# A change to a kernel

A Trainium2 kernel in raw Bass. Each change is traced through the code before it is run; then its result is given, and at the end why.

## The inputs

From the reference program:

~~~python
D_MODEL = 1024
BATCH = 1
SEQ = 512
DEPTH = 1
HEAD_DIM = 64
A_HEADS = 6
A_BRANCHES = ((128, 1), (512, 4), (2048, 16))
B_HEADS = 4
B_KEY_DIM = 32
B_VAL_DIM = 64
B_GATE_RANK = 16
B_GATE_TAU = 16.0
B_CHUNK = 16
C_HEADS = 6
C_BLOCK = 256
C_TOPK = 3
C_QCHUNK = 16
REL_BUCKETS = 32
REL_MAX_DIST = 2048
D_FF = 4 * D_MODEL
EPS = 1e-6
NEG_INF = -1e30
A_WIDTH = A_HEADS * HEAD_DIM
B_QK = B_HEADS * B_KEY_DIM
B_WIDTH = B_HEADS * B_VAL_DIM
C_WIDTH = C_HEADS * HEAD_DIM
MIX_WIDTH = A_WIDTH + B_WIDTH + C_WIDTH
IN_SIZES = (A_WIDTH, A_WIDTH, A_WIDTH, B_QK, B_QK, B_WIDTH, B_WIDTH, B_GATE_RANK, C_WIDTH, C_WIDTH, C_WIDTH)
IN_WIDTH = sum(IN_SIZES)
D_RNN = 1280
RNN_BLOCK = 64
N_RNN_BLOCKS = D_RNN // RNN_BLOCK
CONV_WIDTH = 4
LRU_C = 8.0
N_HEADS_MLA = 16
QK_NOPE = 64
QK_ROPE = 32
V_HEAD = 64
Q_LORA = 384
KV_LORA = 256
ROPE_THETA = 10000.0
Q_BLOCK = 128
D_FF_2 = 2816
FFN_CONV = 3
D_IN = D_RNN + Q_LORA + KV_LORA + QK_ROPE + 2 * D_MODEL
def setup_inputs(seed=0):
    out = dict(first_inputs(seed))
    for name, value in second_inputs(seed + 1).items():
        if name != "x":
            out[name + "_2"] = value
    return out
def setup_inputs(seed=0):
    import zlib
    import numpy as np
    out = dict(_drawn_inputs(seed))
    spreads = {}
    factors = {'norm1_w': 3.622,
     'gla_b_a': 4.137,
     'gla_norm_w': 8.0,
     'norm2_w': 3.366,
     'final_norm_w': 2.829,
     'b_ada_2': 3.409,
     'norm1_g_2': 8.0,
     'conv_b_2': 7.486,
     'b_gate_a_2': 64.0,
     'b_gate_x_2': 64.0,
     'q_norm_g_2': 8.0,
     'w_uq_2': 3.319,
     'kv_norm_g_2': 8.0,
     'norm2_g_2': 8.0,
     'ffn_conv_b_2': 33.593,
     'final_g_2': 7.708}
    for name, (base, spread) in spreads.items():
        noise = np.random.default_rng([zlib.crc32(name.encode()), seed]).standard_normal(out[name].shape)
        drawn = base * np.exp(spread * noise) if base else spread * noise
        out[name] = __import__('jax').numpy.asarray(drawn.astype(out[name].dtype))
    for name, factor in factors.items():
        out[name] = (out[name] * factor).astype(out[name].dtype)
    return out
~~~

## The kernel

This version passes the check below. Parts that the changes do not touch are left out, as marked.

~~~python
import math
from contextlib import ExitStack
import numpy as np
import concourse.bass as bass
from concourse import mybir
F32 = mybir.dt.float32
F32R = mybir.dt.float32r
I32 = mybir.dt.int32
ACT = mybir.ActivationFunctionType
ALU = mybir.AluOpType
AX_X = mybir.AxisListType.X
ds = bass.ds
P = 128
SEQ = 512
D_MODEL = 1024
KT = D_MODEL // P
TB = SEQ // P
# ... lines 18 to 20 left out
HEAD_DIM = 64
A_HEADS = C_HEADS = 6
A_BRANCHES = ((128, 1), (512, 4), (2048, 16))
B_HEADS, B_KEY, B_VAL, B_RANK, B_TAU = 4, 32, 64, 16, 16.0
REL_BUCKETS, REL_MAX_DIST = 32, 2048
A_W, C_W, B_QK, B_W = A_HEADS * HEAD_DIM, C_HEADS * HEAD_DIM, B_HEADS * B_KEY, B_HEADS * B_VAL
COL_AQ, COL_AK, COL_AV = 0, A_W, 2 * A_W
COL_B = 3 * A_W
COL_CQ = COL_B + 2 * B_QK + 2 * B_W + B_RANK
COL_CK, COL_CV = COL_CQ + C_W, COL_CQ + 2 * C_W
NB_B = 7
# ... lines 32 to 38 stand in the diff
ADA_DEEP = 4
ADA_LATE = 7
D_RNN, RNN_BLOCK, CONV_W, LRU_C = 1280, 64, 4, 8.0
RT = D_RNN // P
LOG_TERMS = tuple(range(17, 0, -2))
N_MLA, NOPE, ROPE, VH, Q_LORA, KV_LORA = 16, 64, 32, 64, 384, 256
QKD = NOPE + ROPE
# ... lines 46 to 63 left out
VEC_ROWS = []
_at = 0
for _g in VEC_GROUPS:
    VEC_ROWS.append((_at, sum(n for _, n in _g)))
# ... lines 68 to 71 left out
C_IDENT, C_STRIP = 0, P
SUM_ROWS = P // GLA_GROUP
SUM_GROUPS = SUM_ROWS // B_HEADS
C_HEADSUM = C_STRIP + SEQ
C_INVF = C_HEADSUM + 2 * SUM_ROWS - B_HEADS
C_PHASE, C_TURN, C_EPS = C_INVF + 1, C_INVF + 2, C_INVF + 3
# ... lines 78 to 91 left out
    scale = math.sqrt(HEAD_DIM)
# ... lines 93 to 101 left out
    half = ROPE // 2
# ... lines 103 to 108 left out
def repeat(eng, n, body):
    if n == 1:
        body(0)
    elif n > 1:
        with eng.Fori(0, n) as i:
            body(i)
def peeled(eng, n, body):
    body(0)
    repeat(eng, n - 1, lambda i: body(i + 1))
class Steps:
    def __init__(self, eng, sem):
        self.eng, self.sem, self.before, self.k, self.at, self.inside = eng, sem, 0, 0, 0, False
# ... lines 121 to 123 left out
        self.k, self.at, self.per, self.inside = 0, per * i, per, True
    def leave(self, rounds):
        assert self.k == self.per, (self.k, self.per)
        self.before, self.k, self.at, self.inside = self.before + self.per * rounds, 0, 0, False
    def done(self, ins):
        self.k += 1
        ins.then_inc(self.sem, 1)
        self.eng.wait_ge(self.sem, self.at + (self.before + self.k))
# ... lines 132 to 136 left out
        self.n0, self.b0, self.nb, self.ks = Phase.slots, Phase.blocks, nb, ks
        Phase.slots += nb * len(ks)
        Phase.blocks += nb * counted
    def slot(self, n):
        return (self.n0 + n) % 2
    def bank(self, b):
        return (self.b0 + b) % 2
def hybrid_stack(nc, io, out):
    Phase.slots = Phase.blocks = 0
    ctx = ExitStack()
    with ctx:
        sems = {}
        def S(name):
            if name not in sems:
                sems[name] = ctx.enter_context(nc.semaphore(name))
            return sems[name]
        top = [-(-nc.sbuf_base // 64) * 64]
        def place(name, shape, offset, dt=F32):
            return nc.alloc_sbuf_tensor_at(name, shape, dt, offset=offset)
        def size(shape):
            return 4 * int(np.prod(shape[1:]))
        def keep(name, shape, dt=F32):
# ... lines 159 to 163 left out
        actH = keep("actH", [P, KT, SEQ], F32R)
        actL_at = top[0]
        actL = keep("actL", [P, KT, SEQ], F32R)
# ... lines 167 to 171 left out
        half = keep("half", [P, TB])
# ... lines 173 to 181 left out
        T = [keep(f"T{i}", [P, SEQ]) for i in range(6)]
        R = top[0]
        END = nc.sbuf_usable_end
        ident = const[:, C_IDENT:C_IDENT + P]
        strip = const[:, C_STRIP:C_STRIP + SEQ]
        def headsum(u):
            at = C_HEADSUM + SUM_ROWS - B_HEADS * (u + 1)
            return const[:, at:at + SUM_ROWS]
        epsc = const[:, C_EPS:C_EPS + 1]
        def region(specs, start=R):
            made, at = [], start
            for name, shape, dt in specs:
                made.append(place(name, shape, at, dt))
# ... lines 195 to 209 stand in the diff
            ("wa2", [B_RANK, B_QK], F32)], R + size(bT.shape))
        UH, UL, adaacc = region([
# ... lines 212 to 231 left out
        cg, cv, act2 = region([("cg", [P, 2, SEQ], F32), ("cv", [P, 2, SEQ], F32), ("act2", [P, 2, SEQ], F32)], rest)
        yout, yrow = region([("yout", [P, 2, SEQ], F32), ("yrow", [P, TB, D_MODEL], F32)], rest)
        ps = ctx.enter_context(nc.psum_tensor("ps", [P, 8, SEQ], F32))
# ... lines 235 to 241 stand in the diff
        gOut = Phase(KT)
        gFF = [(Phase(KT, counted=False), Phase(KT, counted=False)) for _ in range(FF_GROUPS)]
# ... lines 244 to 264 left out
        s_ev = S("block_evacuated")
# ... lines 266 to 277 left out
        def landed(ph, j, i=0, per=2):
            slot = ph.slot(j)
            k = len([x for x in range(j + 1) if ph.slot(x) == slot])
            return s_raw[slot], i * (16 * loads[ph] * (per // 2)) + (slot_base[ph][slot] + 16 * loads[ph] * k)
# ... lines 282 to 301 left out
        def _(sp):
# ... lines 303 to 325 left out
            for g, names in enumerate(VEC_GROUPS):
# ... lines 327 to 329 left out
                for name, n in names:
                    if name.startswith("ffn_conv_w"):
                        src = io["ffn_conv_w_2"][int(name[-1])]
                    elif name == "conv_w_2":
                        src = io[name].rearrange("k c -> (k c)")
                    else:
                        src = io[name]
                    sp.dma_start(vrows[r:r + n, g, :], src.rearrange("(r c) -> r c", c=P)).then_inc(S("vec_loaded"), 16)
                    r += n
            for dst, src in ((onehot, io["const_onehot"]), (maskt, io["const_mask"]), (relb, io["rel_bias"]),
                             (wa2, io["gla_w_a2"])):
                sp.dma_start(dst[:], src).then_inc(S("tables_loaded"), 16)
            stream(gB, 2, 1, cols(w_in, KT, lambda i, j: COL_B + 2 * P + P * j), first=2)
            stream(gB, 2, NB_B // 2 - 2, cols(w_in, KT, lambda i, j: 2 * P * i + (COL_B + 4 * P + P * j)), first=4)
            sp.wait_ge(S("tabs_ready"), 2)
            sp.dma_start(tab_dram, tabs[:]).then_inc(S("tab_stored"), 16)
            stream(gB, 1, 1, cols(w_in, KT, lambda i, j: COL_B + P * (NB_B - 1)), first=NB_B - 1)
            sp.wait_ge(S("tab_stored"), 16)
# ... lines 348 to 350 left out
            def qk_load(c, i, j):
                slot = gQK.slot(j)
                load(gQK.n0 + c, slot, [(Wraw[slot][:], w_in[:, :, ds(P * i + bases[j], P)])])
# ... lines 354 to 391 stand in the diff
                    sp.wait_ge(S("a_logits"), 2 * TB * (p - 1))
                for e in range(2):
                    sp.dma_start(Z[:, p % 2, e, :], strip_dram[ds(2 * p + e, 1), :, :].rearrange("h p j -> (h p) j")
# ... lines 395 to 412 left out
            def ff_group(o):
                for gi in range(2):
                    for half in range(2):
                        ph = gFF[gi][half]
                        def body(q, gi=gi, half=half, ph=ph):
                            for h in range(2):
                                for j in range(2):
                                    b = 4 * q + (2 * h + j)
                                    slot = ph.slot(j)
                                    if half == 0:
                                        src = ff1[:, :, ds(P * b + (2 * KT * P * o + KT * P * gi), P)]
                                    else:
                                        src = ff2[ds(2 * o + gi, 1), :, :, ds(P * b, P)].rearrange("g p k c -> (g p) k c")
# ... lines 426 to 480 left out
            for p in range(M_PAIRS):
                slot = gHead.slot(p)
                q_even, q_odd, keys = (Wraw[slot][:, a:b, :] for a, b in ((0, QT), (QT, 2 * QT), (2 * QT, KT)))
                at = 2 * QKD * p
# ... lines 485 to 506 left out
            for t in range(TB):
                sp.wait_ge(S(f"rows_scaled{t % 2}"), t // 2 + 1)
                sp.dma_start(y_rows[:, t, :], yrow[:, t, :]).then_inc(S("stored"), 16)
            sp.wait_ge(S("stored"), 16 * TB)
        @block.gpsimd
        def _(pool):
            def low(n, slot, kts=KT):
                pool.wait_ge(s_hi, n + 1)
                nc.gpsimd.tensor_tensor(WL[slot][:, 0:kts, :], Wraw[slot][:, 0:kts, :],
                                        WH[slot][:, 0:kts, :].bitcast(F32), ALU.subtract).then_inc(s_lo, 1)
            def lows(ph, per, rounds, first=0, extra=0):
                def body(i):
                    for j in range(per):
                        low((per + extra) * i + (ph.n0 + first + j), ph.slot(first + j), ph.ks[(first + j) % len(ph.ks)])
                repeat(pool, rounds, body)
            def power(name, at=0):
                pool.wait_ge(*N(name, "mean", 1))
# ... lines 524 to 546 stand in the diff
                pool.wait_ge(S("a_recip"), TB * p + i + 1)
                nc.gpsimd.tensor_scalar(LP[:, p % 2, 0, off:off + n], LP[:, p % 2, 0, off:off + n],
# ... lines 549 to 604 left out
        def _(act):
            own = Steps(act, S("scalar_steps"))
            A = nc.scalar.activation
            def high(ph, j, n, loaded, kts=KT):
                act.wait_ge(*loaded)
                if not isinstance(n, int) or n >= 2:
                    act.wait_ge(s_mm, n - 1)
                slot = ph.slot(j)
                A(WH[slot][:, 0:kts, :], Wraw[slot][:, 0:kts, :], ACT.Copy).then_inc(s_hi, 1)
# ... lines 614 to 619 left out
            def ff_high(ph, j, o, p, at=0):
                per = FF_SLOTS
                sem, v = landed(ph, j)
# ... lines 623 to 644 left out
            for h in range(2):
                for part in range(h * X_PARTS // 2, (h + 1) * X_PARTS // 2):
                    act.wait_ge(S(f"x_loaded{part}"), 16)
# ... lines 648 to 659 left out
            act.wait_ge(s_ev, gB.b0 + NB_B)
            act.wait_ge(S("gla_zmin"), 1)
            own.done(A(T[1][:], ps[:, 2, :], ACT.Abs, bias=vec[:, VEC["gla_b_a"]:VEC["gla_b_a"] + 1]))
            own.done(A(T[1][:], T[1][:], ACT.Exp, scale=-1.0))
# ... lines 664 to 695 stand in the diff
                act.wait_ge(s_mm, gV.n0 + v + 1)
                if v >= 2:
                    act.wait_ge(S("v_turned"), v - 1)
                A(T[2 + v % 2][:], ps[:, gV.bank(v), :], ACT.Copy).then_inc(s_ev, 1)
# ... lines 700 to 712 stand in the diff
                  ).then_inc(S(pre + "_high"), 1)
            def a_exp(p, i, e):
                n, off = (i + 1) * P, i * (i + 1) // 2 * P
                act.wait_ge(S("a_logits"), 2 * TB * p + 2 * i + e + 1)
                A(LP[:, p % 2, e, off:off + n], LP[:, p % 2, e, off:off + n], ACT.Exp,
                  bias=astat[:, 0, p % 2, i, e:e + 1], scale=-1.0, accum_out=astat[:, 1, p % 2, i, e:e + 1]
                  ).then_inc(S("a_exp"), 1)
            def a_turned(p, i):
                act.wait_ge(S("a_turned"), 2 * TB * p + 2 * i + 1)
                A(PT[:, 0, 0:i + 1, i * P:(i + 1) * P],
                  ps[:, a_bank(p, i, 0), 0:(i + 1) * P].rearrange("p (k q) -> p k q", q=P), ACT.Copy
                  ).then_inc(S("a_pt0"), 1)
            def a_step(p):
                for i in range(TB):
# ... lines 727 to 736 stand in the diff
                a_step(p)
            pair_high("a", PAIRS - 1, actH)
# ... lines 739 to 754 left out
            A(nsp[:, 1, :], nsp[:, 1, :], ACT.Exp, scale=-1.0).then_inc(S("lru_exp"), 1)
# ... lines 756 to 986 left out
        def _(dve):
            own = Steps(dve, S("vector_steps"))
            V = nc.vector
            def vcol(name, k=0):
                return vec[:, VEC[name] + k:VEC[name] + k + 1]
# ... lines 992 to 1047 left out
            def low(name, k, dstL, dstH, shift):
                dve.wait_ge(*N(name, "high", k + 1))
                t = T[2 + k % 4][:]
                if shift is None:
                    V.tensor_tensor(dstL(k), t, dstH(k).bitcast(F32), ALU.subtract).then_inc(S("norm_low"), 1)
                else:
                    V.scalar_tensor_tensor(dstL(k), t, shift(k), dstH(k).bitcast(F32), ALU.add, ALU.subtract
                                           ).then_inc(S("norm_low"), 1)
# ... lines 1056 to 1058 left out
            def vectors(g, bank):
                at, n = VEC_ROWS[g]
# ... lines 1061 to 1080 left out
            dve.wait_ge(s_ev, gB.b0 + NB_B)
            own.done(V.tensor_scalar(gla_query, bT[:, 0, :], float(B_KEY ** -0.5), None, ALU.mult))
            dve.wait_ge(S("gla_z"), 1)
            V.tensor_scalar(T[0][:], ps[:, 2, :], vcol("gla_b_a"), 0.0, ALU.add, ALU.min).then_inc(S("gla_zmin"), 1)
# ... lines 1085 to 1129 stand in the diff
            dve.wait_ge(S("gla_root"), 1)
            own.done(V.reciprocal(T[0][:, 0:TB * B_HEADS], T[0][:, 0:TB * B_HEADS]))
            V.tensor_tensor(oTok[:].rearrange("p t (h v) -> p (t h) v", v=B_VAL),
                            oTok[:].rearrange("p t (h v) -> p (t h) v", v=B_VAL),
# ... lines 1134 to 1148 stand in the diff
                q = lambda t: t[:, ds(p, 1), :].rearrange("p a t -> p (a t)")
                V.tensor_tensor(q(dstL), ps[:, 7, :], q(dstH).bitcast(F32), ALU.subtract).then_inc(S(pre + "_low"), 1)
            SC_A = HEAD_DIM ** -0.5
# ... lines 1152 to 1164 left out
            def a_turned(p, i):
                dve.wait_ge(S("a_turned"), 2 * TB * p + 2 * i + 2)
                V.tensor_copy(PT[:, 1, 0:i + 1, i * P:(i + 1) * P],
                              ps[:, a_bank(p, i, 1), 0:(i + 1) * P].rearrange("p (k q) -> p k q", q=P)
                              ).then_inc(S("a_pt1"), 1)
            def a_step(p):
                if p < PAIRS:
                    dve.wait_ge(S(f"strip_loaded{p % 2}"), 32 * (p // 2 + 1))
                for i in range(TB):
# ... lines 1174 to 1181 stand in the diff
                        if p >= 1:
# ... lines 1183 to 1188 stand in the diff
                a_step(p)
            pair_low("a", PAIRS - 1, actL, actH)
            peeled(dve, KT // 2 - 1, adds(gOut, "n2"))
            adds(gOut, "n2")(KT // 2 - 1)
            dve.wait_ge(s_ev, gOut.b0 + KT)
# ... lines 1194 to 1507 left out
        def _(pe):
# ... lines 1509 to 1513 left out
            def block_product(ph, n, j, q, actin, k0, ready, evac, after=None):
                kts, last = ph.ks[q], q == len(ph.ks) - 1
                slot, bank = ph.slot(len(ph.ks) * j + q), ph.bank(j)
                pe.wait_ge(s_lo, n + 1)
                if q == 0:
                    for sem, v in evac:
                        pe.wait_ge(sem, v)
                for k in range(kts):
                    if ready is not None:
                        pe.wait_ge(*ready(k0 + k))
                    mm = three(ps[:, bank, :], WH[slot][:, k, :], WL[slot][:, k, :], actin(0, k0 + k), actin(1, k0 + k),
                               q == 0 and k == 0, last and k == kts - 1)
                    if k == kts - 1:
                        mm.then_inc(s_mm, 1)
                    if after is not None:
                        after(k)
            def free(b):
                return [(s_ev, b - 1)] if not isinstance(b, int) or b >= 2 else []
            def products(ph, per, rounds, actin, ready=None, first=0, evac=free):
                nk = len(ph.ks)
                def body(i):
                    for j in range(per):
                        k0 = 0
                        for q in range(nk):
                            block_product(ph, per * nk * i + (ph.n0 + nk * (first + j) + q), first + j, q, actin, k0,
                                          ready if j == 0 else None, evac(per * i + (ph.b0 + first + j)))
                            k0 += ph.ks[q]
                repeat(pe, rounds, body)
# ... lines 1542 to 1600 left out
            def turn_vectors(g, bank):
                n = VEC_ROWS[g][1]
                nc.tensor.transpose(ps[:, bank, 0:n], vrows[0:n, g, :], ident[0:n, 0:n]).then_inc(S("vec_transposed"), 1)
# ... lines 1604 to 1610 left out
            pe.wait_ge(S("vec_loaded"), 16 * sum(len(g) for g in VEC_GROUPS[1:]))
# ... lines 1612 to 1619 left out
            mm.then_inc(S("tabs_made"), 1)
            products(gB, 2, NB_B // 2 - 1, x_in, first=2)
# ... lines 1622 to 1650 stand in the diff
                    pe.wait_ge(S("values_turned"), v - 1)
                for t in range(TB):
                    q = slice(t * P, (t + 1) * P)
# ... lines 1654 to 1671 stand in the diff
                    pe.wait_ge(S("a_logits"), 2 * TB * p + 2 * i - 2)
                for e in range(2):
                    q = slice(HEAD_DIM * e, HEAD_DIM * (e + 1))
                    MM(ps[:, a_score_bank(i, e), 0:n], qT[q, p, i * P:(i + 1) * P], kT[q, p, 0:n], start=True, stop=True
# ... lines 1676 to 1681 stand in the diff
                        pe.wait_ge(S("a_pt1"), TB * p + i - 1)
                    if e == 1 and TB * p + i >= 1:
                        pe.wait_ge(S("a_pt0"), TB * p + i)
                    for k in range(i + 1):
# ... lines 1686 to 1715 stand in the diff
            norm_factors("n2")
            n2 = lambda k: N("n2", "low", k + 1)
# ... lines 1718 to 1946 left out
~~~

## The check

Each version is built for the chip and then run in the instruction-level simulator with its race detector on. The run must end, and the outputs must be finite and agree with the reference within bounds. A version can fail by a data race, a semaphore race, a deadlock, NaN or inf, wrong values, a read of memory that it has not written, or a refusal by the build. The simulator fills memory that was never written with NaN and refuses most reads of bytes that still belong to an earlier tile. The race detector takes semaphore waits and drains, with what follows from them, as order. Queue order serves between TensorE's matmuls and transposes, except in the row-tile case below; on another engine it does not order a compute instruction's write after an earlier compute instruction's read, whatever the distance. It also counts as data races, when nothing orders them, two engines on one PSUM bank and 32-partition quadrant, reads included; two matmuls from different row tiles of one tiling mode into one bank and quadrant; and two Pool instructions in which different Q7 cores both read or both write the same 16 partitions, the cores being counted from each operand's start partition. A wait on an engine's compute instruction covers its earlier compute instructions. Most reads of SBUF or PSUM bytes last written under another tensor's name are refused, padding included.

## Change 1, to the kernel above

~~~diff
--- before.py
+++ after.py
@@ -32,7 +32,8 @@
 PAIRS = (A_HEADS + C_HEADS) // 2
 TAB = SEQ + P
 GLA_GROUP = 4
-GLA_GROUPS = B_VAL // GLA_GROUP
+CHUNK = 32
+CHUNKS = SEQ // CHUNK
 FF_GROUPS = 4 * D_MODEL // D_MODEL
 ADA_COLS = 6 * D_MODEL // KT
 X_PARTS = 4
@@ -195,15 +196,29 @@
                 at += -(-size(shape) // 64) * 64
             assert at <= END, (at, END)
             return made
-        bT, qT, kT, Vt, oTok, oSq, Z, vb, kvp, scanned, qs = region([
+        bT, qT, kT, Vt, oTok, oSq, Z, gqk, gpre, gQp, gKc, gkTok, gvTok, gskew, gband, gbandT = region([
             ("bT", [P, NB_B, SEQ], F32), ("qT", [P, PAIRS, SEQ], F32), ("kT", [P, PAIRS, SEQ], F32),
             ("Vt", [P, PAIRS, TB, P], F32), ("oTok", [P, TB, B_W], F32),
             ("oSq", [P, TB, B_W], F32), ("Z", [P, 2, 2, SEQ], F32),
-            ("vb", [P, 2, GLA_GROUP, SEQ], F32), ("kvp", [P, GLA_GROUP, SEQ], F32), ("scanned", [P, 2, SEQ], F32),
-            ("qs", [P, 2, GLA_GROUP, SEQ], F32)])
-        vb0 = R + sum(size(t.shape) for t in (bT, qT, kT, Vt, oTok, oSq, Z))
+            ("gqk", [P, 2 * GLA_GROUP, SEQ], F32), ("gpre", [P, 3, SEQ], F32), ("gQp", [P, SEQ], F32),
+            ("gKc", [P, SEQ], F32), ("gkTok", [P, TB, P], F32), ("gvTok", [P, TB, B_W], F32),
+            ("gskew", [P, TB, B_HEADS, 2 * CHUNK], F32), ("gband", [P, TB * B_HEADS, CHUNK], F32),
+            ("gbandT", [P, TB * B_HEADS, CHUNK], F32)])
+        at_vt = R + size(bT.shape) + size(qT.shape) + size(kT.shape)
+        vb0 = at_vt + sum(size(t.shape) for t in (Vt, oTok, oSq, Z))
+        gU, gG, gS = region([(name, [P, B_VAL, CHUNKS], F32) for name in ("gU", "gG", "gS")], at_vt)
+        gE = (T[0], T[1], T[4])
+        ON_PE = {"values_turned": 0, "scores_turned": 2, "keys_turned": 3, "updates": 4, "read_out": 5, "tokens_turned": 6}
+        ON_ACT = {"values_out": 0, "chunk_decay": 2, "scores_out": 3, "keys_out": 4, "updates_out": 5, "tokens_out": 7}
+        ON_DVE = {"prefixed": 0, "skewed": 1, "states": 5, "band_turned": 7}
+        def G(name, n=1):
+            for sem, steps in (("gla_on_pe", ON_PE), ("gla_on_act", ON_ACT), ("gla_on_dve", ON_DVE)):
+                if name in steps:
+                    return S(sem), steps[name] + n
+        def chunked(t):
+            return t.rearrange("p (c i) -> p c i", i=CHUNK)
         (LP,) = region([("LP", [P, 2, 2, TB * (TB + 1) // 2 * P], F32)], vb0)
-        (PT,) = region([("PT", [P, 2, TB, SEQ], F32)], vb0 + size(vb.shape) + size(kvp.shape) + size(scanned.shape))
+        (PT,) = region([("PT", [P, 2, TB, SEQ], F32)], vb0 + size(LP.shape))
         xn, vrows, onehot, maskt, relb, tabs, wa2 = region([
             ("xn", [P, TB, D_MODEL], F32), ("vrows", [P, len(VEC_GROUPS), P], F32), ("onehot", [REL_BUCKETS, TAB], F32),
             ("maskt", [2 * PAIRS, TAB], F32), ("relb", [REL_BUCKETS, 2 * PAIRS], F32), ("tabs", [2 * PAIRS, TAB], F32),
@@ -235,7 +250,7 @@
         gla_decay, gla_query = ps[:, 4, :], ps[:, 7, :]
         tab_dram = nc.dram_tensor("tab_dram", [2 * PAIRS, TAB], F32, kind="Internal").ap()
         strip_dram = nc.dram_tensor("strip_dram", [2 * PAIRS, P, SEQ], F32, kind="Internal").ap()
-        bv_dram = nc.dram_tensor("bv_dram", [B_W, SEQ], F32, kind="Internal").ap()
+        skew_dram = nc.dram_tensor("skew_dram", [P, TB * B_HEADS * 2 * CHUNK], F32, kind="Internal").ap()
         gB = Phase(NB_B)
         gQK = Phase(4 * PAIRS // 2)
         gV = Phase(PAIRS)
@@ -354,38 +369,22 @@
             def v_load(c, i, j):
                 slot = gV.slot(j)
                 load(gQK.n0 + c, slot, [(Wraw[slot][:], w_in[:, :, ds(P * i + (COL_AV, COL_CV)[j], P)])])
-            qk_load(0, 0, 0)
-            qk_load(1, 0, 1)
-            sp.wait_ge(s_ev, gB.b0 + 4)
-            sp.dma_start(bv_dram.rearrange("(k p) t -> p k t", p=P), bT[:, 2:4, :]).then_inc(S("bv_stored"), 16)
-            sp.wait_ge(S("bv_stored"), 16)
-            def gla_values(g, par):
-                if not isinstance(g, int) or g >= 2:
-                    sp.wait_ge(S("gla_scanned"), GLA_GROUP * g - GLA_GROUP)
-                for h in range(B_HEADS):
-                    src = bv_dram[ds(h * B_VAL + GLA_GROUP * g, GLA_GROUP), :].rearrange("v t -> (v t)")
-                    sp.dma_start(vb[h * B_KEY:(h + 1) * B_KEY, par, :, :].rearrange("p v t -> p (v t)"),
-                                 src.unsqueeze(0).to_broadcast([B_KEY, GLA_GROUP * SEQ])
-                                 ).then_inc(S(f"gla_values{par}"), 16)
-            gla_values(0, 0)
-            gla_values(1, 1)
-            qk_load(2, 0, 2)
-            qk_load(3, 0, 3)
-            gla_values(2, 0)
-            def qk_round(i):
-                for j in range(4):
-                    qk_load(4 * i + (4 + j), i + 1, j)
-                    gla_values(4 * i + (3 + j), (3 + j) % 2)
-            repeat(sp, 2, qk_round)
+            for c in range(4 * PAIRS // 2):
+                qk_load(c, c // 4, c % 4)
+                if c == 10:
+                    sp.wait_ge(*G("skewed", TB))
+                    sp.dma_start(skew_dram, gskew[:].rearrange("p t h x -> p (t h x)")
+                                 ).then_inc(S("gla_skew_stored"), 16)
+                    sp.wait_ge(S("gla_skew_stored"), 16)
+                    row = TB * B_HEADS * 2 * CHUNK
+                    for b in range(P // CHUNK):
+                        sp.dma_start(gband[b * CHUNK:(b + 1) * CHUNK, :, :],
+                                     bass.AP(skew_dram.tensor, b * CHUNK * row + CHUNK - 1,
+                                             [[row - 1, CHUNK], [2 * CHUNK, TB * B_HEADS], [1, CHUNK]])
+                                     ).then_inc(S("gla_band_loaded"), 16)
             qk_blocks = 4 * PAIRS // 2
-            def v_round(i):
-                for j in range(2):
-                    v_load(2 * i + (qk_blocks + j), i, j)
-                    gla_values(2 * i + (qk_blocks - 1 + j), (qk_blocks - 1 + j) % 2)
-            repeat(sp, PAIRS // 2 - 1, v_round)
-            v_load(qk_blocks + PAIRS - 2, PAIRS // 2 - 1, 0)
-            gla_values(GLA_GROUPS - 1, (GLA_GROUPS - 1) % 2)
-            v_load(qk_blocks + PAIRS - 1, PAIRS // 2 - 1, 1)
+            for v in range(PAIRS):
+                v_load(qk_blocks + v, v // 2, v % 2)
             sp.wait_ge(S("strips_stored"), 16)
             def strips(p):
                 if p >= 2:
@@ -524,23 +523,17 @@
                 nc.gpsimd.tensor_tensor(rtok[:, at + 1, :], rtok[:, at, :], half[:], ALU.pow).then_inc(S("norm_power"), 1)
             nc.gpsimd.memset(half[:], -0.5).then_inc(S("half_set"), 1)
             nc.gpsimd.memset(ones[:], 1.0).then_inc(S("ones_set"), 1)
+            nc.gpsimd.memset(gqk[:], 0.0).then_inc(S("gla_cleared"), 1)
+            nc.gpsimd.memset(gpre[:], 0.0).then_inc(S("gla_cleared"), 1)
+            nc.gpsimd.memset(gG[:], 0.0).then_inc(S("gla_cleared"), 1)
+            nc.gpsimd.memset(gskew[:], 0.0).then_inc(S("gla_cleared"), 1)
             pool.wait_ge(S("half_set"), 1)
             power("n1")
             lows(gB, 2, 1)
             lows(gB, 2, NB_B // 2 - 1, first=2)
             lows(gB, 1, 1, first=NB_B - 1)
-            def gla_products(g, par):
-                pool.wait_ge(S(f"gla_values{par}"), 32 * g + (64 - 32 * par))
-                for j in range(GLA_GROUP - par):
-                    if not isinstance(g, int) or g > 0:
-                        pool.wait_ge(S("gla_scanned"), GLA_GROUP * g + (j + 1 - GLA_GROUP))
-                    nc.gpsimd.tensor_tensor(kvp[:, j, :], bT[:, 1, :], vb[:, par, j, :], ALU.mult).then_inc(S("gla_kv"), 1)
-            lows(gQK, 2, 1)
-            def gla_round(i):
-                for j in range(2):
-                    gla_products(2 * i + j, j)
-                    low(2 * i + (gQK.n0 + 2 + j), gQK.slot(j))
-            peeled(pool, GLA_GROUPS // 2, gla_round)
+            lows(gQK, 2, 2 * PAIRS // 2)
+            lows(gV, 2, PAIRS // 2)
             lows(gOut, 2, 1)
             def a_normalize(p, i):
                 n, off = (i + 1) * P, i * (i + 1) // 2 * P
@@ -664,32 +657,67 @@
             A(T[1][:], T[1][:], ACT.Ln, bias=ones[:, 0:1]).then_inc(S("gla_log"), 1)
             act.wait_ge(S("gla_logsig"), 1)
             A(gla_decay, T[0][:], ACT.Exp, scale=1.0 / B_TAU).then_inc(S("gla_alpha"), 1)
+            act.wait_ge(S("gla_cleared"), 4)
+            A(chunked(gpre[:, 0, :])[:, :, 1:], chunked(T[0][:])[:, :, 1:], ACT.Exp, scale=1.0 / B_TAU
+              ).then_inc(S("gla_factors"), 1)
+            A(chunked(gpre[:, 1, :])[:, :, 0:1], chunked(T[0][:])[:, :, 0:1], ACT.Exp, scale=1.0 / B_TAU
+              ).then_inc(S("gla_factors"), 1)
             A(bT[:, 4:6, :], bT[:, 4:6, :], ACT.Silu).then_inc(S("gla_silu"), 1)
             act.wait_ge(S("tab_stored"), 16)
             def qk_evac(i, j):
                 act.wait_ge(s_mm, 4 * i + (gQK.n0 + j + 1))
                 A((qT, kT)[j % 2][:, ds(i + (PAIRS // 2) * (j // 2), 1), :].rearrange("p a t -> p (a t)"),
                   ps[:, gQK.bank(j), :], ACT.Copy).then_inc(s_ev, 1)
-            def qk_round(i):
-                for j in range(4):
-                    high(gQK, 2 + j, 4 * i + (gQK.n0 + 2 + j), landed(gQK, 2 + j, i, 4))
-                    qk_evac(i, j)
-            repeat(act, PAIRS // 2 - 1, qk_round)
-            last = PAIRS // 2 - 1
-            for j in range(4):
-                if j < 2:
-                    high(gQK, 2 + j, 4 * last + gQK.n0 + 2 + j, landed(gQK, 2 + j, last, 4))
+            def gla_values_out():
+                for e in range(2):
+                    act.wait_ge(*G("values_turned", e + 1))
+                    A(gvTok[:, :, e * P:(e + 1) * P], ps[:, 5 + e, :].rearrange("p (t d) -> p t d", d=P), ACT.Copy
+                      ).then_inc(S("gla_on_act"), 1)
+            def gla_chunk_decay():
+                act.wait_ge(*G("prefixed", 1))
+                A(gG[:, :, 1:], chunked(gpre[:, 2, :])[:, 1:, CHUNK - 1].unsqueeze(1).to_broadcast([P, B_VAL, CHUNKS - 1]),
+                  ACT.Copy).then_inc(S("gla_on_act"), 1)
+            def gla_scores_out():
+                act.wait_ge(S("gla_summed"), SUM_GROUPS)
+                A(T[5][:], ps[:, 2, :], ACT.Copy).then_inc(S("gla_on_act"), 1)
+            def gla_keys_out():
+                act.wait_ge(*G("keys_turned", 1))
+                A(gkTok[:].rearrange("p t d -> p (t d)"), ps[:, 5, :], ACT.Copy).then_inc(S("gla_on_act"), 1)
+            def gla_updates_out():
+                act.wait_ge(*G("updates", 1))
+                half = CHUNKS // 2
+                for b in range(2):
+                    A(gU[:, :, b * half:(b + 1) * half], ps[:, 5 + b, :].rearrange("p (c v) -> p v c", v=B_VAL), ACT.Copy
+                      ).then_inc(S("gla_on_act"), 1)
+            def gla_tokens_out():
+                act.wait_ge(*G("read_out", 1))
+                for b in range(2):
+                    A(oTok[:, 2 * b:2 * b + 2, :].rearrange("p t d -> p (t d)"), ps[:, 2 + b, :], ACT.Copy
+                      ).then_inc(S("gla_on_act"), 1)
+            for n in range(2 * PAIRS):
+                if n + 2 < 2 * PAIRS:
+                    high(gQK, 2 + n % 4, gQK.n0 + n + 2, landed(gQK, 2 + n % 4, n // 4, 4))
                 else:
-                    high(gV, j - 2, gV.n0 + j - 2, landed(gV, j - 2))
-                qk_evac(last, j)
+                    high(gV, n + 2 - 2 * PAIRS, gV.n0 + n + 2 - 2 * PAIRS, landed(gV, n + 2 - 2 * PAIRS))
+                qk_evac(n // 4, n % 4)
+                if n == 0:
+                    gla_values_out()
+                if n == 1:
+                    gla_chunk_decay()
+                if n == 6:
+                    gla_scores_out()
+                if n == 7:
+                    gla_keys_out()
+                if n == 8:
+                    gla_updates_out()
+                if n == 10:
+                    gla_tokens_out()
+            act.wait_ge(S("gla_ms"), 1)
+            A(T[0][:, 0:16], T[0][:, 0:16], ACT.Sqrt, bias=epsc, scale=1.0 / B_VAL).then_inc(S("gla_root"), 1)
             def values_turned(v):
                 act.wait_ge(S("v_turned"), v + 1)
                 A(Vt[:, v // 2 + PAIRS // 2 * (v % 2), :, :].rearrange("p t d -> p (t d)"), ps[:, 5 + v % 2, :], ACT.Copy
                   ).then_inc(S("values_turned"), 1)
-            def sums_out(b):
-                act.wait_ge(S("gla_summed"), (b + 1) * GLA_GROUP * SUM_GROUPS)
-                A(T[b][:], ps[:, 2 + b, :], ACT.Copy).then_inc(S("gla_out_of_psum"), 1)
-            sums_out(0)
             for v in range(PAIRS):
                 if v + 2 < PAIRS:
                     high(gV, v + 2, gV.n0 + v + 2, landed(gV, v + 2))
@@ -700,13 +728,10 @@
                 if v:
                     values_turned(v - 1)
             values_turned(PAIRS - 1)
-            sums_out(1)
-            act.wait_ge(S("gla_ms"), 1)
-            A(T[0][:, 0:16], T[0][:, 0:16], ACT.Sqrt, bias=epsc, scale=1.0 / B_VAL).then_inc(S("gla_root"), 1)
             highs(gOut, 2, 1)
             for e in range(2):
                 act.wait_ge(S("gla_out"), e + 1)
-                A(actH[:, 2 * A_W // P + e, :], T[2 + e][:], ACT.Copy).then_inc(S("gla_high"), 1)
+                A(actH[:, 2 * A_W // P + e, :], bT[:, 4 + e, :], ACT.Copy).then_inc(S("gla_high"), 1)
             def pair_high(pre, p, dst):
                 act.wait_ge(S(pre + "_weighted"), p + 1)
                 A(dst[:, ds(p, 1), :].rearrange("p a t -> p (a t)"), ps[:, 7, :], ACT.Copy
@@ -727,10 +752,10 @@
                     if p < PAIRS:
                         a_exp(p, i, 0)
                         a_exp(p, i, 1)
-                    if p >= 2 and i == 1:
-                        pair_high("a", p - 2, actH)
                     if 1 <= i and 1 <= p:
                         a_turned(p - 1, i - 1)
+                if p >= 2:
+                    pair_high("a", p - 2, actH)
                 if p >= 1:
                     a_turned(p - 1, TB - 1)
             for p in range(PAIRS + 1):
@@ -1085,45 +1110,47 @@
             dve.wait_ge(S("gla_log"), 1)
             V.tensor_tensor(T[0][:], T[0][:], T[1][:], ALU.subtract).then_inc(S("gla_logsig"), 1)
             dve.wait_ge(S("gla_alpha"), 1)
-            def gla_last_product(g, par):
-                dve.wait_ge(S(f"gla_values{par}"), 32 * g + (64 - 32 * par))
-                dve.wait_ge(S("gla_scanned"), GLA_GROUP * g)
-                V.tensor_tensor(kvp[:, GLA_GROUP - 1, :], bT[:, 1, :], vb[:, par, GLA_GROUP - 1, :], ALU.mult
-                                ).then_inc(S("gla_kv_last"), 1)
-            def gla_scan(i, par, j):
-                g = 2 * i + par
-                if j < GLA_GROUP - par:
-                    dve.wait_ge(S("gla_kv"), (2 * GLA_GROUP - 1) * i + (GLA_GROUP * par + j + 1))
-                else:
-                    dve.wait_ge(S("gla_kv_last"), i + 1)
-                if not isinstance(g, int) or g > 0 or j >= 2:
-                    dve.wait_ge(S("gla_read"), GLA_GROUP * g + (j - 1))
-                V.tensor_tensor_scan(scanned[:, j % 2, :], gla_decay, kvp[:, j, :], 0.0, ALU.mult, ALU.add
-                                     ).then_inc(S("gla_scanned"), 1)
-            def gla_read(g, par, j):
-                dve.wait_ge(S("gla_scanned"), GLA_GROUP * g + (j + 1))
-                if not isinstance(g, int) or g >= 2:
-                    dve.wait_ge(S("gla_summed"), GLA_GROUP * g + (j + 1 - 2 * GLA_GROUP))
-                V.tensor_tensor(qs[:, par, j, :], scanned[:, j % 2, :], gla_query, ALU.mult).then_inc(S("gla_read"), 1)
-            def gla_round(i):
-                for par in range(2):
-                    g = 2 * i + par
-                    if par:
-                        gla_last_product(g, par)
-                    gla_scan(i, par, 0)
-                    gla_scan(i, par, 1)
-                    for j in range(2, GLA_GROUP):
-                        gla_read(g, par, j - 2)
-                        gla_scan(i, par, j)
-                    gla_read(g, par, GLA_GROUP - 2)
-                    gla_read(g, par, GLA_GROUP - 1)
-            peeled(dve, GLA_GROUPS // 2, gla_round)
+            dve.wait_ge(S("gla_factors"), 2)
+            own.done(V.tensor_tensor_scan(gpre[:, 2, :], gpre[:, 0, :], gpre[:, 1, :], 0.0, ALU.mult, ALU.add))
+            V.tensor_tensor(gQp[:], gpre[:, 2, :], gla_query, ALU.mult).then_inc(S("gla_on_dve"), 1)
+            def carried_keys(d):
+                return chunked(gE[d % 3][:] if d else bT[:, 1, :])
+            def gla_carry(d):
+                if d >= 2:
+                    dve.wait_ge(S("gla_carried"), d - 1)
+                if d >= 4:
+                    dve.wait_ge(S("gla_weighted"), d - 2)
+                    dve.wait_ge(S("gla_kept"), d - 2)
+                V.tensor_tensor(carried_keys(d)[:, :, d:], chunked(gla_decay)[:, :, d:], carried_keys(d - 1)[:, :, d - 1:CHUNK - 1],
+                                ALU.mult).then_inc(S("gla_carried"), 1)
+            def gla_weigh(d):
+                if d:
+                    dve.wait_ge(S("gla_carried"), d)
+                if d >= 2 * GLA_GROUP:
+                    dve.wait_ge(S("gla_summed"), d // GLA_GROUP - 1)
+                V.tensor_tensor(chunked(gqk[:, d % (2 * GLA_GROUP), :])[:, :, d:], carried_keys(d)[:, :, d:],
+                                chunked(gla_query)[:, :, d:], ALU.mult).then_inc(S("gla_weighted"), 1)
+                V.tensor_copy(chunked(gKc[:])[:, :, CHUNK - 1 - d:CHUNK - d], carried_keys(d)[:, :, CHUNK - 1:]
+                              ).then_inc(S("gla_kept"), 1)
+            gla_carry(1)
+            for d in range(CHUNK):
+                gla_weigh(d)
+                if d + 2 < CHUNK:
+                    gla_carry(d + 2)
+            dve.wait_ge(*G("scores_turned", 1))
+            for t in range(TB):
+                V.tensor_copy(gskew[:, t, :, 0:CHUNK].rearrange("p h (s g) -> p h s g", g=GLA_GROUP),
+                              ps[:, 3, t * P:(t + 1) * P].rearrange("p (g s h) -> p h s g", g=GLA_GROUP, s=SUM_GROUPS)
+                              ).then_inc(S("gla_on_dve"), 1)
+            dve.wait_ge(*G("updates_out", 2))
+            dve.wait_ge(*G("chunk_decay", 1))
             for b in range(2):
-                dve.wait_ge(S("gla_tokens"), b + 1)
-                for t in range(TB):
-                    own.done(V.tensor_copy(
-                        oTok[:, t, :].rearrange("p (h b u j) -> p b h u j", b=2, u=SUM_GROUPS, j=GLA_GROUP)[:, b],
-                        ps[:, 2 + b, t * P:(t + 1) * P].rearrange("p (j u h) -> p h u j", j=GLA_GROUP, u=SUM_GROUPS)))
+                part = lambda t: t[:, b * B_VAL // 2:(b + 1) * B_VAL // 2, :].rearrange("p v c -> p (v c)")
+                V.tensor_tensor_scan(part(gS), part(gG), part(gU), 0.0, ALU.mult, ALU.add).then_inc(S("gla_on_dve"), 1)
+            dve.wait_ge(S("gla_band_loaded"), 16 * P // CHUNK)
+            V.transpose(gbandT[:].rearrange("p g j -> p (g j)"), gband[:].rearrange("p g j -> p (g j)")
+                        ).then_inc(S("gla_on_dve"), 1)
+            dve.wait_ge(*G("tokens_out", 2))
             own.done(V.tensor_tensor(oSq[:], oTok[:], oTok[:], ALU.mult))
             V.tensor_reduce(T[0][:, 0:TB * B_HEADS], oSq[:].rearrange("p t (h v) -> p (t h) v", v=B_VAL), AX_X, ALU.add
                             ).then_inc(S("gla_ms"), 1)
@@ -1134,15 +1161,14 @@
                             T[0][:, 0:TB * B_HEADS].unsqueeze(2).to_broadcast([P, TB * B_HEADS, B_VAL]), ALU.mult
                             ).then_inc(S("gla_normed"), 1)
             for e in range(2):
-                dve.wait_ge(S("gla_turned"), e + 1)
+                dve.wait_ge(*G("tokens_turned", e + 1))
                 dve.wait_ge(S("gla_silu"), 1)
-                dve.wait_ge(S("v_turned"), PAIRS)
-                V.scalar_tensor_tensor(T[2 + e][:], ps[:, 5 + e, :], vcol("gla_norm_w", e), bT[:, 4 + e, :], ALU.mult, ALU.mult
+                V.scalar_tensor_tensor(bT[:, 4 + e, :], ps[:, 2 + e, :], vcol("gla_norm_w", e), bT[:, 4 + e, :], ALU.mult, ALU.mult
                                        ).then_inc(S("gla_out"), 1)
             for e in range(2):
                 dve.wait_ge(S("gla_high"), e + 1)
                 k = 2 * A_W // P + e
-                V.tensor_tensor(actL[:, k, :], T[2 + e][:], actH[:, k, :].bitcast(F32), ALU.subtract
+                V.tensor_tensor(actL[:, k, :], bT[:, 4 + e, :], actH[:, k, :].bitcast(F32), ALU.subtract
                                 ).then_inc(S("gla_low"), 1)
             def pair_low(pre, p, dstL, dstH):
                 dve.wait_ge(S(pre + "_high"), p + 1)
@@ -1174,8 +1200,6 @@
                     if p < PAIRS:
                         a_logits(p, i, 0)
                         a_logits(p, i, 1)
-                    if p >= 2 and i == 2:
-                        pair_low("a", p - 2, actL, actH)
                     if 1 <= i:
                         if p < PAIRS:
                             a_recips(p, i - 1)
@@ -1183,6 +1207,8 @@
                             a_turned(p - 1, i - 1)
                 if p < PAIRS:
                     a_recips(p, TB - 1)
+                if p >= 2:
+                    pair_low("a", p - 2, actL, actH)
                 if p >= 1:
                     a_turned(p - 1, TB - 1)
             for p in range(PAIRS + 1):
@@ -1622,29 +1648,75 @@
             products(gB, 1, 1, x_in, first=NB_B - 1)
             pe.wait_ge(s_ev, gB.b0 + NB_B)
             MM(ps[:, 2, :], wa2[:], bT[0:B_RANK, NB_B - 1, :], start=True, stop=True).then_inc(S("gla_z"), 1)
-            def gla_sums(g, par):
-                bank, u = 2 + g // SUM_GROUPS, g % SUM_GROUPS
+            def gla_turn_values():
+                for e in range(2):
+                    for t in range(TB):
+                        mm = nc.tensor.transpose(ps[:, 5 + e, t * P:(t + 1) * P], bT[:, 2 + e, t * P:(t + 1) * P], ident)
+                    mm.then_inc(S("gla_on_pe"), 1)
+            def gla_sum(u):
+                pe.wait_ge(S("gla_weighted"), GLA_GROUP * (u + 1))
+                for g in range(GLA_GROUP):
+                    d, rows = GLA_GROUP * u + g, SUM_ROWS * (GLA_GROUP - 1 - g)
+                    first = d if u else 0
+                    mm = MM(chunked(ps[rows:rows + SUM_ROWS, 2, :])[:, :, first:], headsum(SUM_GROUPS - 1 - u),
+                            chunked(gqk[:, d % (2 * GLA_GROUP), :])[:, :, first:], start=(u == 0), stop=(u == SUM_GROUPS - 1))
+                mm.then_inc(S("gla_summed"), 1)
+            def gla_turn_scores():
+                pe.wait_ge(*G("scores_out", 1))
+                for t in range(TB):
+                    mm = nc.tensor.transpose(ps[:, 3, t * P:(t + 1) * P], T[5][:, t * P:(t + 1) * P], ident)
+                mm.then_inc(S("gla_on_pe"), 1)
+                pe.wait_ge(S("gla_kept"), CHUNK)
+                pe.wait_ge(*G("values_out", 2))
+                for t in range(TB):
+                    mm = nc.tensor.transpose(ps[:, 5, t * P:(t + 1) * P], gKc[:, t * P:(t + 1) * P], ident)
+                mm.then_inc(S("gla_on_pe"), 1)
+            def gla_update():
+                pe.wait_ge(*G("keys_out", 1))
+                for c in range(CHUNKS):
+                    t, rows, at = c * CHUNK // P, slice(c * CHUNK % P, c * CHUNK % P + CHUNK), c % (CHUNKS // 2) * B_VAL
+                    for h in range(B_HEADS):
+                        k = slice(h * B_KEY, (h + 1) * B_KEY)
+                        mm = MM(ps[k, 5 + c // (CHUNKS // 2), at:at + B_VAL], gkTok[rows, t, k],
+                                gvTok[rows, t, h * B_VAL:(h + 1) * B_VAL], start=True, stop=True)
+                mm.then_inc(S("gla_on_pe"), 1)
+            def gla_read():
+                pe.wait_ge(*G("states", 2))
+                pe.wait_ge(*G("band_turned", 1))
+                for c in range(CHUNKS):
+                    t, rows = c * CHUNK // P, slice(c * CHUNK % P, c * CHUNK % P + CHUNK)
+                    for h in range(B_HEADS):
+                        at = t % 2 * B_W + h * B_VAL
+                        o = ps[rows, 2 + t // 2, at:at + B_VAL]
+                        mm = MM(o, gbandT[rows, t * B_HEADS + h, :], gvTok[rows, t, h * B_VAL:(h + 1) * B_VAL],
+                                start=True, stop=(c == 0))
+                        if c:
+                            k = slice(h * B_KEY, (h + 1) * B_KEY)
+                            mm = MM(o, gQp[k, c * CHUNK:(c + 1) * CHUNK], gS[k, :, c - 1], start=False, stop=True)
+                mm.then_inc(S("gla_on_pe"), 1)
+            def gla_turn_tokens():
+                pe.wait_ge(S("gla_normed"), 1)
+                for e in range(2):
+                    for t in range(TB):
+                        mm = nc.tensor.transpose(ps[:, 2 + e, t * P:(t + 1) * P], oTok[:, t, e * P:(e + 1) * P], ident)
+                    mm.then_inc(S("gla_on_pe"), 1)
+            def gla_between(n):
                 def after(k):
-                    if k != KT // 2:
-                        return
-                    pe.wait_ge(S("gla_read"), GLA_GROUP * g + GLA_GROUP)
-                    for j in range(GLA_GROUP):
-                        mm = MM(ps[SUM_ROWS * j:SUM_ROWS * (j + 1), bank, :], headsum(u), qs[:, par, j, :],
-                                start=(u == 0), stop=(u == SUM_GROUPS - 1))
-                    mm.then_inc(S("gla_summed"), GLA_GROUP)
+                    if n == 0 and k == 2:
+                        gla_turn_values()
+                    if 3 <= n < 7 and k in (2, 6):
+                        gla_sum(2 * (n - 3) + (k == 6))
+                    if n == 7 and k == 4:
+                        gla_turn_scores()
+                    if n == 8 and k == 4:
+                        gla_update()
+                    if n == 10 and k == 4:
+                        gla_read()
+                    if n == 12 and k == 4:
+                        gla_turn_tokens()
                 return after
-            def turn_sums(b):
-                pe.wait_ge(S("gla_out_of_psum"), b + 1)
-                for t in range(TB):
-                    mm = nc.tensor.transpose(ps[:, 2 + b, t * P:(t + 1) * P], T[b][:, t * P:(t + 1) * P], ident)
-                mm.then_inc(S("gla_tokens"), 1)
-            products(gQK, 2, 1, x_in)
-            def qk_round(i):
-                for j in range(2):
-                    block_product(gQK, 2 * i + (gQK.n0 + 2 + j), j, 0, x_in, 0, None, free(2 * i + (gQK.b0 + 2 + j)),
-                                  gla_sums(2 * i + j, j))
-            for i in range(PAIRS - 1):
-                qk_round(i)
+            for n in range(2 * PAIRS):
+                block_product(gQK, gQK.n0 + n, n, 0, x_in, 0, None, free(gQK.b0 + n), gla_between(n))
             def turn_values(v):
                 pe.wait_ge(s_ev, gV.b0 + v + 1)
                 if v >= 2:
@@ -1654,18 +1726,11 @@
                     mm = nc.tensor.transpose(ps[:, 5 + v % 2, q], T[2 + v % 2][:, q], ident)
                 mm.then_inc(S("v_turned"), 1)
             for v in range(PAIRS):
-                block_product(gV, gV.n0 + v, v, 0, x_in, 0, None, free(gV.b0 + v), gla_sums(2 * PAIRS - 2 + v, v % 2))
+                block_product(gV, gV.n0 + v, v, 0, x_in, 0, None, free(gV.b0 + v), gla_between(2 * PAIRS + v))
                 if v:
                     turn_values(v - 1)
-                if v == 1:
-                    turn_sums(0)
             turn_values(PAIRS - 1)
-            turn_sums(1)
-            pe.wait_ge(S("gla_normed"), 1)
-            for e in range(2):
-                for t in range(TB):
-                    mm = nc.tensor.transpose(ps[:, 5 + e, t * P:(t + 1) * P], oTok[:, t, e * P:(e + 1) * P], ident)
-                mm.then_inc(S("gla_turned"), 1)
+            pe.wait_ge(S("gla_out"), 2)
             def a_scores(p, i):
                 n = (i + 1) * P
                 if p > 0 or i >= 2:
@@ -1676,6 +1741,8 @@
                        ).then_inc(S("a_scored"), 1)
             def a_turn(p, i):
                 off = i * (i + 1) // 2 * P
+                if p == 0 and i == 0:
+                    pe.wait_ge(S("values_turned"), PAIRS)
                 for e in range(2):
                     pe.wait_ge(S(f"a_normed{e}"), TB * p + i + 1)
                     if e == 0 and TB * p + i >= 2:
@@ -1686,30 +1753,34 @@
                         mm = nc.tensor.transpose(ps[:, a_bank(p, i, e), k * P:(k + 1) * P],
                                                  LP[:, p % 2, e, off + k * P:off + (k + 1) * P], ident)
                     mm.then_inc(S("a_turned"), 1)
-            def a_weigh(p):
-                pe.wait_ge(S("a_pt0"), TB * (p + 1))
-                pe.wait_ge(S("a_pt1"), TB * (p + 1))
-                if p > 0:
+            def a_weigh(p, i):
+                pe.wait_ge(S("a_pt0"), TB * p + i + 1)
+                pe.wait_ge(S("a_pt1"), TB * p + i + 1)
+                if p > 0 and i == 0:
                     pe.wait_ge(S("a_low"), p)
-                for k in range(TB):
+                t = slice(i * P, (i + 1) * P)
+                for k in range(i + 1):
                     for e in range(2):
                         q = slice(HEAD_DIM * e, HEAD_DIM * (e + 1))
-                        mm = MM(ps[q, 7, k * P:SEQ], Vt[:, p, k, q], PT[:, e, k, k * P:SEQ], start=(k == 0), stop=(k == TB - 1))
-                mm.then_inc(S("a_weighted"), 1)
+                        mm = MM(ps[q, 7, t], Vt[:, p, k, q], PT[:, e, k, t], start=(k == 0), stop=(k == i))
+                if i == TB - 1:
+                    mm.then_inc(S("a_weighted"), 1)
             def a_step(p):
                 for i in range(TB):
                     if p < PAIRS:
                         a_scores(p, i)
                     if i == 1 and p >= 2:
-                        a_weigh(p - 2)
+                        a_weigh(p - 2, 0)
+                    if i >= 1 and p >= 2:
+                        a_weigh(p - 2, i)
                     if i >= 1 and p >= 1:
                         a_turn(p - 1, i - 1)
                 if p >= 1:
                     a_turn(p - 1, TB - 1)
-            pe.wait_ge(S("values_turned"), PAIRS)
             for p in range(PAIRS + 1):
                 a_step(p)
-            a_weigh(PAIRS - 1)
+            for i in range(TB):
+                a_weigh(PAIRS - 1, i)
             pair_product(gOut, gOut.n0, x_in, lambda k: (S("a_low"), k + 1) if k < PAIRS else (S("gla_low"), k + 1 - PAIRS),
                          lambda j: free(gOut.b0 + j), [*range(PAIRS, KT), *range(PAIRS)])
             products(gOut, 2, KT // 2 - 1, x_in, first=2)
~~~

### Trace

1. Hunks in order.
- Constants: `CHUNK = 32`, `CHUNKS = 16`.
- Regions: new `gqk`…`gbandT` from `vb0`; `gU`, `gG`, `gS` placed at `at_vt`; `PT` moved to follow `LP`; step tables `ON_PE`, `ON_ACT`, `ON_DVE`.
- DRAM: `skew_dram` replaces `bv_dram`.
- SP: value broadcasts removed; skew store and four band loads at `c == 10`.
- Pool: four memsets; kv products removed.
- ACT: `gla_factors`, six evacuations between QK blocks, `gla_root` moved, output taken from `bT[:, 4+e]`, `pair_high` moved.
- DVE: carry/weigh loop, skew copies, state scans, 32x32 transpose, `pair_low` moved.
- PE: sums to bank 2, transposes to banks 3, 5, 6, updates to banks 5 and 6, read-out to banks 2 and 3, `a_weigh` split by `i`.

2. Space and overlays. New tensors from `vb0`: 16384 + 6144 + 2048 + 2048 + 2048 + 4096 + 4096 + 2048 + 2048 = 40960 bytes, against 45056 before. `gU`, `gG`, `gS` take 3 x 4096 = 12288, exactly `Vt`. `LP` is 20480 and `PT` 16384, ending at 36864. Is `gS` overwritten as `Vt` too early? ACT writes `Vt` after `v_turned`, which PE issues after `gla_read`. That closes it. `wa2` and `tabs` may reach into `gU`; the first ACT write of `gU` follows `tab_stored` and `gla_zmin`. The memset of `gG` lies 4096 bytes further; `VEC_GROUPS` and the starts of other regions are left out.

3. Step counts. `gla_on_pe`: values 1, 2 (n=0), scores 3 and keys 4 (n=7), updates 5 (n=8), read 6 (n=10), tokens 7, 8 (n=12). ACT order: values 1, 2, decay 3, scores 4, keys 5, updates 6, 7, tokens 8, 9 (`tokens_out: 7` plus 2 is 9). DVE: prefixed 1, skewed 2 to 5, states 6, 7, band 8. Each table matches its engine's program order, so every wait meets the intended increment.

4. Could the new waits form a cycle? SP blocks after `qk_load(10)` on `skewed` 5, which needs PE block 7 and ACT n=6. ACT at n=8 needs load 10, already issued, and at n=9 load 11, issued after the band loads. PE block 8 waits `keys_out`, done by ACT at n=7. PE block 10 waits `states`, which needs `updates_out` at n=8. `gla_weigh(8)` waits `gla_summed` 1, given by block 3 once `gla_weighted` reaches 4. No cycle appears in the printed lines.

5. Band arithmetic. `headsum(7 - u)` together with rows `32 * (3 - g)` puts offset d = 4u + g at column 31 - d of `gskew`. For token r of block b the load starts at `b*32*1024 + 31 + r*1023`, that is, column 31 - r of partition 32b + r. Element j then reads column 31 - r + j, which is d = r - j. For j > r it reads columns 32 and above, zero from the memset. The largest index is 127*1024 + 991, inside 128*1024. The transpose gives [j, r] per 32x32 block, the stationary layout wanted. The store is waited for by `gla_skew_stored` 16, and all four loads by 64.

6. Sum groups in bank 2. Is a never-written `gqk` element read? u=0 reads all columns, covered by the memset; later u start at `first = d`, which `gla_weigh(d)` wrote. Slot reuse at d=8 waits `gla_summed` 1. The four outputs use four quadrants, and each matmul contracts all 128 partitions, so no second row tile arises. `gla_weighted` 4(u+1) orders PE behind DVE. Closed.

7. Scan states. `gG[:, :, 0]` stays zero from the memset, so the flattened scan restarts at each v; columns 1 to 15 get each chunk's total decay. `gpre` row 0 is zero and row 1 carries alpha at each chunk start, so the prefix restarts too. `gla_factors` 2 orders both writes. The values are right.

8. `gla_update`: `mm = MM(ps[k, 5 + c // (CHUNKS // 2), at:at + B_VAL], gkTok[rows, t, k], gvTok[rows, t, ...])`. The operands start at partition `c * 32 % 128` with 32 rows, and the output covers 32 partitions `k`, so these are 32x32 tiles at row `32*(c % 4)`, column `32*h`.
- c=0, h=0: row tile 0, bank 5, partitions 0-31, columns 0-63.
- c=1, h=0: row tile 32, bank 5, partitions 0-31, columns 64-127.
- c=7, h=0: row tile 96, same bank and quadrant; c=8 moves to bank 6 and the pattern repeats.

Do disjoint columns make this safe? The Trainium skill's PSUM page says that different row tiles may not access one PSUM bank at the same time, that software must synchronize them, and that two writes from different row tiles of one tiling mode into one bank and quadrant raise a collision, or silently give wrong sums at narrow widths. The check names the same pair as a data race and excludes row tiles from queue order.

9. Does anything order c=0 against c=1? The only PE wait in the function is `pe.wait_ge(*G("keys_out", 1))`, before the loop. The only increment is after it: `mm.then_inc(S("gla_on_pe"), 1)`. No wait or drain stands between the chunks, and only three other matmuls (h=1, 2, 3) separate c=0, h=0 from c=1, h=0. The TensorE page says that tiles on different row groups run concurrently, with starts about 4 ns apart. Its statement that matmuls finish in program order does not keep two of them from writing in the same cycle. The body of `MM` is left out; nothing printed gives it a wait. The suspicion stands.

10. `gla_read` repeats the fault more tightly. `MM(o, gbandT[rows, ...], gvTok[rows, ...])` uses row tile `32*(c % 4)`; the next, `MM(o, gQp[k, ...], gS[k, :, c - 1], start=False)`, uses row tile `32*h`. For c=1, h=0 these are 32 and 0, into the very same 64 columns of bank 2, partitions 32-63. The second must add to the first, yet nothing orders them. For c=4, h=0 both are row tile 0, but h=1 changes tile in the same quadrant. This is reached at block 10, after block 8.

11. Attention part. `a_weigh(p, i)` contracts 128 partitions per matmul, with outputs in two halves of bank 7; its start flag clears only its own bank and quadrants, where the earlier query block is already finished. The `a_pt0` and `a_pt1` waits of TB*p + i + 1 cover `PT[:, e, 0:i+1, t]`. `a_low` p still precedes reuse of bank 7. `a_scores` puts its two 64-row operands into `a_score_bank(i, e)`, which takes e as an argument. Nothing new here.

12. Weighing. Buffers, counts and the chunk algebra close. What remains is the row-tile conflict, met first in `gla_update` at c=0 and c=1 into bank 5, then in `gla_read` in banks 2 and 3. It follows from the static tile positions and the absence of any wait, so it is present on every schedule. Were a result compared, its numbers might even come out right; the race detector is expected to stop the run before that. The forecast is a data race on PSUM.

Verdict before the run: it fails with a data race (chance of passing: 6 in 100).

### Result

The version failed with a data race.

~~~text
PsumBankConflict: PSUM bank conflict (core 0): PE WRITE(ps) and the earlier PE WRITE(ps) both use PSUM bank 5, partitions 0-31, and nothing orders them: the earlier instruction is PE instruction #484 and engine PE is only synchronized with PE instructions through #468. PSUM collision: two Tensor Engine matmuls from different row tiles (stationary operands at SBUF partitions 0 and 32, tiling mode 32x32) write the same PSUM bank quadrant (partitions 0-31 and 0-31) without ordering. The PE array runs different row tiles of one tiling mode concurrently; on trn2 this is NRT error 1004 (PSUM_COLLISION) at 4 or more fp32 columns per matmul and silently wrong sums at 1-2 columns.
Prior Instruction I-7488 :  PE Matmult wait:S[gla_on_act]>=5 out=[dt.float32@ps_set+2560:[[4096, 32], [1, 64]]] in=[dt.float32@gvTok_87_set:[[1024, 32], [1, 64]], dt.float32@gkTok_86_set:[[512, 32], [1, 32]]] start_tensor_calc=True stop_tensor_calc=True tile_size=(32, 32) tile_position=(0, 0) 
Current Instruction I-7492 :  PE Matmult out=[dt.float32@ps_set+2624:[[4096, 32], [1, 64]]] in=[dt.float32@gvTok_87_set+32768:[[1024, 32], [1, 64]], dt.float32@gkTok_86_set+16384:[[512, 32], [1, 32]]] start_tensor_calc=True stop_tensor_calc=True tile_size=(32, 32) tile_position=(32, 0) 
~~~

## Trying a fix

Steps 8 to 10 found this. I-7488 is c=0, h=0 in `gla_update`, tile position (0, 0); I-7492 is c=1, h=0, tile position (32, 0); both write bank 5, partitions 0-31. Synchronization stops at PE #468, before #484. `gla_read` needs the same completion waits between row tiles.

~~~diff
--- before.py
+++ after.py
@@ -1672,4 +1672,5 @@
                     mm = nc.tensor.transpose(ps[:, 5, t * P:(t + 1) * P], gKc[:, t * P:(t + 1) * P], ident)
                 mm.then_inc(S("gla_on_pe"), 1)
+            tiles = Steps(pe, S("gla_row_tiles"))
             def gla_update():
                 pe.wait_ge(*G("keys_out", 1))
@@ -1680,4 +1681,6 @@
                         mm = MM(ps[k, 5 + c // (CHUNKS // 2), at:at + B_VAL], gkTok[rows, t, k],
                                 gvTok[rows, t, h * B_VAL:(h + 1) * B_VAL], start=True, stop=True)
+                    if c < CHUNKS - 1:
+                        tiles.done(mm)
                 mm.then_inc(S("gla_on_pe"), 1)
             def gla_read():
@@ -1692,6 +1695,9 @@
                                 start=True, stop=(c == 0))
                         if c:
+                            tiles.done(mm)
                             k = slice(h * B_KEY, (h + 1) * B_KEY)
                             mm = MM(o, gQp[k, c * CHUNK:(c + 1) * CHUNK], gS[k, :, c - 1], start=False, stop=True)
+                            if c < CHUNKS - 1 or h < B_HEADS - 1:
+                                tiles.done(mm)
                 mm.then_inc(S("gla_on_pe"), 1)
             def gla_turn_tokens():
~~~

In `gla_update` each chunk's last matmul is awaited before the row tile changes. In `gla_read` every matmul from c=1 on is awaited, while c=0 keeps one row tile; start flags and order stay. The counts are 15 and 119, and each final matmul still increments only `gla_on_pe`. The added semaphore must fit the 256 on the core, of which some are reserved. The larger risk is a fault hidden later, in the read-out or the overlays of the attention part, whose bank functions are left out. Chance of passing: 77 in 100.

The patched version passed the check.

The run confirms that the waits in `gla_update` and `gla_read` satisfy the check; the patched version was not run on a chip. It is a cure by completion order. It gives up the overlap of row tiles, and in `gla_read` it also waits where h equals `c % 4` and the row tile stays the same. The forecast's "every matmul from c=1 on is awaited" is false: the final one is not. The `gla_read` hunk was not tested alone.

## Why change 1 failed

The deciding rule comes from the check's message and the Trainium skill's PSUM page: two row tiles of one tiling mode may not write one bank and quadrant unordered, even at disjoint columns. Before the change, `gla_sums` contracted all 128 partitions of `qs`, so no second row tile arose there.

A chip could be harmed wherever two such writes overlap in time: the page gives error 1004 for them at four or more columns, and these have 64.

The trace in hindsight. The forecast of a data race was right. Steps 8 and 9 decided it, naming the very pair reported.

Step 1's inventory is loose: `gla_chunk_decay` copies from SBUF and is no evacuation, and the token transposes also write bank 2. The recounted sums hold: 40960 bytes against 45056, `keys_out` at 5, and a largest band index of 131039.

The result settles the doubt about the unseen body of `MM` in step 9: no ordering was there. Step 10's conflict in `gla_read` was never reported, since the first error stopped the version; the patched version orders those matmuls too. Step 2 left `VEC_GROUPS` open, and step 11 rested on the unseen `a_score_bank`; the patched version passed with both unchanged.

To carry over. When a change splits a contraction into 32-row or 64-row matmuls, list the row tile, bank and output quadrant of each matmul, neighbours or not. Require a completion wait or a drain between any two from different row tiles of one tiling mode that share a bank and quadrant, even at disjoint columns.
